# A change to a kernel

A Trainium2 kernel in Tile. Each change is traced through the code before it is run; then its result is given, and at the end why.

## The inputs

From the reference program:

~~~python
D_MODEL = 1024
BATCH = 1
SEQ = 1024
DEPTH = 1
HEAD_DIM = 64
D_MIX = D_MODEL
RWKV_WIDTH = D_MIX // 2
ATTN_WIDTH = D_MIX - RWKV_WIDTH
RWKV_HEADS = RWKV_WIDTH // HEAD_DIM
ATTN_HEADS = ATTN_WIDTH // HEAD_DIM
W_LORA = max(32, int(round(1.8 * RWKV_WIDTH ** 0.5 / 32)) * 32)
A_LORA = max(32, int(round(1.8 * RWKV_WIDTH ** 0.5 / 32)) * 32)
G_LORA = max(32, int(round(0.6 * RWKV_WIDTH ** 0.8 / 32)) * 32)
RWKV_COLS = 3 * RWKV_WIDTH + W_LORA + A_LORA + G_LORA
ATTN_COLS = 3 * ATTN_WIDTH
PROJ_COLS = RWKV_COLS + ATTN_COLS
D_FF = -(-8 * D_MODEL // (3 * 128)) * 128
CONV_WIDTH = 3
ROPE_THETA = 500000.0
ROT_DIM = HEAD_DIM // 4
DILATED_PATTERNS = ((128, 1), (512, 4), (2048, 16))
ATTN_BLOCK = 128
NORM_EPS = 1e-6
GN_EPS = 64e-5
kernel_name = 'hymba_rwkv7_dilated_convffn'
_first_inputs = setup_inputs
_narrow_inputs = setup_inputs
~~~

The reference program's inputs, by name, type and shape:

~~~text
x: float32 [1, 1024, 1024]
mix_norm_gain: float32 [1, 1024]
w_in: float32 [1, 1024, 3232]
rwkv_shift_mix: float32 [1, 1696]
w0: float32 [1, 512]
w_lora_up: float32 [1, 32, 512]
a0: float32 [1, 512]
a_lora_up: float32 [1, 32, 512]
g_lora_up: float32 [1, 96, 512]
k_k: float32 [1, 512]
k_a: float32 [1, 512]
r_k: float32 [1, 8, 64]
ln_x_w: float32 [1, 512]
ln_x_b: float32 [1, 512]
attn_norm_gain: float32 [1, 512]
w_out: float32 [1, 1024, 1024]
ffn_norm_gain: float32 [1, 1024]
w_ffn_up: float32 [1, 1024, 5632]
ffn_conv_w: float32 [1, 3, 2816]
ffn_conv_b: float32 [1, 2816]
w_ffn_down: float32 [1, 2816, 1024]
final_norm_gain: float32 [1024]
~~~

## The kernel

This version passes the check below. Parts that the changes do not touch are left out, as marked.

~~~python
import bisect
import math
from contextlib import ExitStack
from itertools import product
import concourse.bass as bass
import concourse.tile as tile
from concourse import mybir
from concourse._compat import with_exitstack
F32 = mybir.dt.float32
F32R = mybir.dt.float32r
AF = mybir.ActivationFunctionType
ALU = mybir.AluOpType
AX = mybir.AxisListType
PSUM = bass.MemoryType.PSUM
DRAM = bass.MemoryType.DRAM
P = 128
S = 1024
D = 1024
# ... lines 19 to 23 left out
NCH = S // CH
D_FF = 2816
NF = D_FF // P
# ... lines 27 to 35 left out
for _name, _w in (
    ("mixg", 8), ("ffng", 8), ("sh_r", 4), ("sh_k", 4), ("sh_v", 4), ("sh_wa", 1), ("sh_g", 1),
    ("w0", 4), ("a0", 4), ("k_k", 4), ("k_a", 4), ("r_k", 4), ("ln_w", 4), ("ln_b", 4), ("attn_g", 8),
    ("cw0", NF), ("cw1", NF), ("cw2", NF), ("cb", NF),
# ... lines 40 to 45 left out
    return ap.bitcast(F32)
class Op:
    def __init__(self, how, fn, rank, after, bufs, lag, share):
        self.how, self.fn, self.rank, self.lag, self.share = how, fn, rank, lag, share
        self.eng = None
# ... lines 51 to 56 stand in the diff
    def free_at(self):
        return None if any(o.end is None for o in self.ops) else max(o.end for o in self.ops)
class Plan:
    HOP = {"PE": 0.25, "DVE": 0.2, "ACT": 0.25, "POOL": 0.2, "SP": 0.1}
    SAME = {"PE": 0.0, "DVE": 0.1, "ACT": 0.1, "POOL": 0.1, "SP": 0.0}
# ... lines 62 to 75 stand in the diff
        o.order = self.count
        o.wait = 0
        for d in o.after:
            if d.end is None:
                o.wait += 1
                d.users.append(o)
        if not o.wait:
            self._ready(o)
        return o
    def _ready(self, o):
        for eng in o.how:
            bisect.insort(self.todo.setdefault(eng, []), o, key=lambda x: (x.rank, x.order))
    def _start(self, o, eng):
# ... lines 89 to 94 stand in the diff
                k = new[b.ring] = new.get(b.ring, 0) + 1
                u, n = self.used[b.ring], self.rings[b.ring]
                if len(u) + k > n:
                    f = u[len(u) + k - 1 - n].free_at() if k <= n else None
                    if f is None:
# ... lines 100 to 102 left out
    def _cools(self, o, s):
        if s > max((d.end for d in o.after), default=0.0) + self.PATIENCE:
            return False
        t = s + o.how["PE"]
        w = t - self.WINDOW
        return sum(max(0.0, b - max(a, w)) * f for a, b, f in [*self.last, (s, t, o.share)]) < self.ACTIVE * self.WINDOW
    def run(self, until=None):
        until = list(until) if until is not None else None
        while any(self.todo.values()):
# ... lines 112 to 114 left out
            for eng, ops in self.todo.items():
                got = [(s, i) for i, o in enumerate(ops[:80]) if (s := self._start(o, eng)) is not None]
# ... lines 117 to 121 left out
                if eng == "PE" and ops[i].share < 0.7 and self._cools(ops[i], s):
                    s, i = next(((s, i) for s, i in got if ops[i].share > 0.7), got[0])
                if best is None or s + ops[i].how[eng] * (len(ops[i].how) > 1) < best[0]:
                    best = s + ops[i].how[eng] * (len(ops[i].how) > 1), s, eng, i
# ... lines 126 to 128 left out
            for e in o.how:
                self.todo[e].remove(o)
            for b in o.bufs:
                if b.t is None:
                    b.t = b.make()
                    self.used[b.ring].append(b)
            o.fn(eng) if len(o.how) > 1 else o.fn()
# ... lines 136 to 141 stand in the diff
                self.moved = max(self.moved, self.free[eng] + 0.6) + o.lag
                o.end = self.moved + 0.9
            for u in o.users:
                u.wait -= 1
                if not u.wait:
# ... lines 147 to 152 left out
def planned_layer(ctx: ExitStack, tc: tile.TileContext, a, out):
    nc = tc.nc
    x_d, w_in, w_out = a["x"], a["w_in"], a["w_out"]
    w_up, w_down = a["w_up"], a["w_down"]
    ps = ctx.enter_context(tc.tile_pool(name="ps", bufs=2, space=PSUM))
    dr = ctx.enter_context(tc.tile_pool(name="dr", bufs=1, space=DRAM))
    cp = ctx.enter_context(tc.tile_pool(name="cp", bufs=1))
    st = ctx.enter_context(tc.tile_pool(name="st", bufs=2))
    plan = Plan()
    chain = {}
# ... lines 163 to 168 stand in the diff
    def ring2(tag, n, shape, pool):
        new = ring(tag, n, shape, pool)
        return new, lambda name: plan.buf(tag, lambda: pool.tile(shape, F32R, tag=tag, name=name, bufs=n))
    turns = []
# ... lines 173 to 178 stand in the diff
            return pool.tile([P, 512], F32, tag=tag, name=name)
        return plan.buf("t", make)
    def pe(us):
        return {PE: us}
    def dve(n, k=1):
        return {DVE: k * (0.07 + n / 960)}
    def act(n):
        return {ACT: 0.05 + n / 1200}
    def either(n):
        return {**act(n), **dve(n)}
    def pool(us):
        return {POOL: us}
    LOW = {DVE: 1.14, POOL: 2.3}
    COPY = {ACT: 0.95, DVE: 0.6}
    def copy(eng, out, in_):
        if eng == ACT:
            nc.scalar.copy(out, in_)
        else:
            nc.vector.tensor_copy(out, in_)
# ... lines 198 to 206 left out
    def load(buf_, out, src, us, rank, after=(), more=()):
        return plan.op({SP: 0.5}, lambda: nc.sync.dma_start(out=out(), in_=src()), rank, after, [buf_, *more], us)
    def fetch(t, src, us, rank, after=()):
# ... lines 210 to 230 left out
    grow_out = plan.op(
        {SP: 0.5},
        lambda: nc.sync.dma_start(out=grow_d.rearrange("o (k p) -> p (o k)", p=P), in_=par[:, g_ : g_ + KD]), -150, [par_in],
        lag=1.0,
# ... lines 235 to 246 left out
    act_d = dr.tile([NF, P, S], F32, name="act_d")
# ... lines 248 to 251 left out
    def norm_turn(nm, g, src, gain, dst, R, jk_n, there=False):
        xs, done = [], []
        for i, (x_, after, bufs) in enumerate(src):
# ... lines 255 to 268 left out
        for k in range(KD):
# ... lines 270 to 278 left out
            o2 = plan.op(
                {DVE: 0.4},
                lambda pt=pt, hi=hi, lo=lo, by=by: nc.vector.scalar_tensor_tensor(
# ... lines 282 to 300 left out
    h_in = []
    with tc.tile_pool(name="xp", bufs=1) as xp:
# ... lines 303 to 313 left out
        cst2_in = fetch(pc_, a["consts2"], 0.55, -185, x_last)
# ... lines 315 to 317 left out
        def in_proj(cols, name, R, evacuate, after=None, Rw=None, twice=False, cut=1):
            raw, hi, lo = w_n(f"wr_{name}"), h_n(f"wh_{name}"), wl_n(f"wl_{name}")
# ... lines 320 to 335 left out
            o = chain["w"] = plan.op(COPY, lambda eng: copy(eng, parted(hi.t), wide()), Rw, ins, [raw, hi, lo])
            o2 = plan.op(
                pool(2.3), lambda: lower(POOL, parted(lo.t), wide(), parted(hi.t)), Rw, [o], [raw, hi, lo]
            )
            outs = []
            for n in range(2):
                acc = acc_n(f"pb_{name}_{n}")
                d, c = None, 1 if n else cut
                for q, k in product(range(c), range(KD)):
                    w = 512 // c
                    ts_, cs = slice(n * 512 + q * w, n * 512 + (q + 1) * w), slice(q * w, (q + 1) * w)
                    def step(k=k, acc=acc, ts_=ts_, cs=cs):
                        nc.tensor.matmul(acc.t[:m, cs], hi.t[:, k, :m], hT_hi[k][:, ts_], start=(k == 0), stop=False)
                        nc.tensor.matmul(acc.t[:m, cs], hi.t[:, k, :m], hT_lo[k][:, ts_], start=False, stop=False)
# ... lines 350 to 356 stand in the diff
        def shift_mix(sh, dst, R, name, bufs=()):
            carry = st.tile([P, 1], F32, name=f"carry_{name}", bufs=1)
            def evacuate(n, acc, m, d):
                mu = par[:m, _off["sh_r"] + sh : _off["sh_r"] + sh + 1]
                c0 = n * 512
                def shifted():
                    t = dst()
                    nc.vector.scalar_tensor_tensor(
                        t[:m, c0 + 1 : c0 + 512], acc.t[:m, 0:511], mu, t[:m, c0 + 1 : c0 + 512], ALU.mult, ALU.add
                    )
                    if n:
                        nc.vector.scalar_tensor_tensor(
                            t[:m, 512:513], carry[:m], mu, t[:m, 512:513], ALU.mult, ALU.add
                        )
                    else:
                        nc.vector.tensor_copy(carry[:m], acc.t[:m, 511:512])
                o = plan.op(
                    {ACT: 0.57, DVE: 0.66},
                    lambda eng: scaled(eng, dst()[:m, c0 : c0 + 512], acc.t[:m], omm[:m, sh : sh + 1]), R, [d, par_in],
# ... lines 376 to 403 left out
        xg = pa_.tile([P, 2, S], F32R, name="xg")
# ... lines 405 to 407 left out
        o = plan.op({DVE: 0.67}, lambda: nc.vector.tensor_scalar(zg.t[gr], zg.t[gr], 0.5, 0.5, ALU.mult, ALU.add), -197, [o], [zg])
        o = plan.op(COPY, lambda eng: copy(eng, xg[gr, 0], zg.t[gr]), -197, [o], [zg])
        xg_in = plan.op(LOW, lambda eng: lower(eng, xg[gr, 1], zg.t[gr], xg[gr, 0]), -197, [o], [zg])
        o = load(glr, lambda: glr.t[gr, 0:RW], lambda: a["g_lora"], 0.6, -183, x_last)
        o = plan.op(either(512), lambda eng: copy(eng, gl[gr, 0], glr.t[gr, 0:RW]), -183, [o], [glr])
        gl_in = plan.op(
            {DVE: 0.6, POOL: 1.2}, lambda eng: lower(eng, gl[gr, 1], glr.t[gr, 0:RW], gl[gr, 0]), -183, [o], [glr]
        )
        prep_out = []
        def gate(ft, R):
            t, fs = tmp_n(f"gs{ft}"), slice(ft * P, (ft + 1) * P)
            done = []
            for n in range(2):
                pg = t_new(f"pg{ft}_{n}")
# ... lines 422 to 428 stand in the diff
    pb_ = prep_pools.enter_context(tc.tile_pool(name="prepB", bufs=1))
    pend = cp.tile([P, NFT, NCH], F32, name="pend")
    krv_n = {nm: ring(nm, 2, [P, S], pb_) for nm in "krv"}
    cum_n, tha_n, kk_n = ring("cum", 2, [P, S], pb_), ring("tha", 2, [P, S], pb_), ring("kk", 2, [P, S], pb_)
# ... lines 433 to 436 left out
    bones_in = plan.op({DVE: 0.2}, lambda: nc.vector.tensor_copy(bones_r, bones), -180, [cst2_in])
    def prep(ft):
        R = -190 + 10 * ft
# ... lines 440 to 446 left out
        gate(ft, R)
        cum, dec, tha, kk = cum_n(f"cum{ft}"), dec_n(f"dec{ft}"), tha_n(f"tha{ft}"), kk_n(f"kk{ft}")
        def lora_up(which, dst):
            done = []
            for n in range(2):
                pl = t_new(f"pl{ft}_{which}_{n}")
                def go(n=n, pl=pl):
                    nc.tensor.matmul(pl.t, lwh[:, which, fs], xwa[:, hs[n]], start=True, stop=False)
                    nc.tensor.matmul(pl.t, lwl[:, which, fs], xwa[:, hs[n]], start=False, stop=True)
                def tanh(n=n, pl=pl):
                    b = 4 * which + ft
                    nc.scalar.activation(dst.t[:, hs[n]], pl.t, AF.Tanh, bias=hp[:, b : b + 1], scale=0.5)
                o = plan.op(pe(0.43), go, R, [xwa_in, lw_in], [pl, dst])
                done.append(plan.op({ACT: 0.6}, tanh, R, [o, par_in], [pl, dst]))
            return done
        w_in_ = lora_up(0, cum)
        o = plan.op({DVE: 0.67}, lambda: nc.vector.tensor_scalar(cum.t, cum.t, 0.5, 0.5, ALU.mult, ALU.add), R, w_in_, [cum])
        def scans():
# ... lines 465 to 471 stand in the diff
        prep_out.append(pend_in)
        pinv = cum
        p_in = plan.op({ACT: 1.0}, lambda: nc.scalar.activation(cum.t, cum.t, AF.Exp, scale=DECAY_C), R, [d_in], [cum])
        a_in = lora_up(1, tha)
# ... lines 476 to 485 left out
        rnb_in = plan.op(
            either(1024),
            lambda eng: copy(eng, rnb.t.rearrange("p i (e d) -> p (i e) d", d=HD), rn[:, :, None].broadcast_to([P, 16, HD])),
# ... lines 489 to 500 left out
        ar, bk = par_n(f"par{ft}"), pbk_n(f"pbk{ft}")
# ... lines 502 to 511 left out
        o2 = plan.op(
            {DVE: 1.14}, stt(lambda: bk.t[:, :, 0], lambda: cv(kk.t), 0.5, lambda: cv(cum.t), ALU.mult, ALU.mult), R,
            [o, p_in], [bk, kk, cum],
        )
# ... lines 516 to 528 left out
        done = []
# ... lines 530 to 551 left out
    def attn_in(j, after=None):
        R = 200 + j
        def evacuate(n, acc, m, d):
            spl = spl_n(f"spl{j}_{n}")
            def put(eng):
# ... lines 557 to 566 left out
    NQ, QC, NP = S // P, P // CH, 8 * P // CH
# ... lines 568 to 571 left out
    pch = left.enter_context(tc.tile_pool(name="pch", bufs=1, space=PSUM))
    pxt = left.enter_context(tc.tile_pool(name="pxt", bufs=2, space=PSUM))
    rf = right.enter_context(tc.tile_pool(name="rf", bufs=1, side="right"))
    pzu, pzs = pch.tile([P, 512], F32, name="pzu"), pch.tile([P, 512], F32, name="pzs")
# ... lines 576 to 588 left out
    def unit(q):
        qs = slice(q * P, (q + 1) * P)
        q2 = slice(q * 2 * P, (q + 1) * 2 * P)
        RB, RC, RD, RF = 50 + q, 45 + q, 30 + q, 75 + q
        ar, bk, vt = ar_n(f"AR{q}"), bk_n(f"BK{q}"), v_n(f"v{q}")
        loads = [
            load(
                b, lambda b=b: b.t.rearrange("p (f c) a t -> p f (c a t)", f=NFT),
                lambda src=src: src[:, :, q2].rearrange("f p t -> p f t"), 1.5, RB,
            )
            for b, src in ((bk, bk_d), (ar, ar_d))
        ]
        vload = load(vt, lambda: vt.t, lambda: v_d[:, :, qs].rearrange("f p t -> p f t"), 0.8, RB)
        gm, uv, bkt = gm_n(f"Gm{q}"), uv_n(f"UV{q}"), bkt_n(f"BKt{q}")
        masked = []
        for c in range(QC):
            pg = [t_new(f"pgm{q}_{c}_{e}") for e in range(2)]
            def grams(c=c, pg=pg):
                for ft in range(NFT):
                    for e in range(2):
                        nc.tensor.matmul(
                            pg[e].t[:, ft * P : (ft + 1) * P],
                            bk.t[ers[e], ft * QC + c].rearrange("p a t -> p (a t)"),
# ... lines 612 to 618 stand in the diff
                        gm.t[:, c].rearrange("p (f e) t -> p f e t", e=2)[:, :, e, :],
                        pg[e].t.rearrange("p (f t) -> p f t", t=P),
                        gmask[:, None, :].broadcast_to([P, NFT, P]),
                    )
                masked.append(plan.op(dve(512), mask, RB, [g], [pg[e], gm]))
        def g3():
            return gm.t.rearrange("p c h t -> p (c h) t")
# ... lines 626 to 628 left out
        stored = [
            load(gm, lambda b=b: md[b].rearrange("q s t -> s q t"), lambda b=b: g3()[blocks[b], :, blocks[b]], 0.4, RC, masked)
            for b in range(2)
        ]
        zero = [plan.op(pool(1.0), lambda: nc.gpsimd.memset(uv.t[0:64], 0.0), RB, (), [uv])]
        vtr = t_new(f"pv{q}")
        def turn_v():
# ... lines 636 to 638 left out
        vput = [
# ... lines 640 to 644 left out
        bput = []
# ... lines 646 to 663 left out
        prev = [
# ... lines 665 to 673 left out
        for k in range(1, 31):
# ... lines 675 to 682 left out
            def add(k=k, r=r, t3=t3):
                nc.vector.tensor_tensor(mp.t[:, 0:r, k + 1 :], mp.t[:, 0:r, k + 1 :], t3(), ALU.add)
            us = 0.07 + r * n / 960
            prev = [plan.op({DVE: us}, mul, RC, prev, [mk, mp, tmp])]
            prev = [plan.op({DVE: us}, add, RC, prev, [mp, tmp])]
# ... lines 688 to 694 left out
        inv = inv_n(f"inv{q}")
        o = load(inv, lambda: inv.t[64:96], lambda: mdo[0].rearrange("q s t -> s q t"), 0.4, RC, back)
        tr = plan.op(
            dve(512),
            lambda: nc.vector.transpose(
                inv.t[0:32].rearrange("p q t -> p (q t)"), inv.t[64:96].rearrange("p q t -> p (q t)")
            ),
            RC, [o], [inv],
        )
        put = [
            load(gm, lambda b=b: g3()[blocks[b], :, blocks[b]], lambda b=b: mdo[b].rearrange("q s t -> s q t"), 0.4, RC, back)
            for b in range(2)
        ]
        pt = t_new(f"pd{q}")
        def low1():
            for j in range(NP):
                nc.tensor.matmul(
                    pt.t[32:64, j * 32 : (j + 1) * 32], g3()[0:32, j, 32:64], inv.t[0:32, j, :], start=True, stop=True
                )
        def low2():
            for j in range(NP):
# ... lines 716 to 726 stand in the diff
        )
        yt = y_n(f"Y{q}")
        ys = []
        for c in range(QC):
            cc = q * QC + c
            old, last = chain.get("state"), cc == NCH - 1
            o = None
            if cc:
                def zmm(c=c, old=old):
                    for ft in range(NFT):
                        nc.tensor.matmul(
# ... lines 738 to 761 stand in the diff
                        nc.tensor.matmul(
                            pzs[ers[h % 2], hss[h // 2]], bkt.t[:, c, hss[h]], uv.t[:, c, hss[h]], start=True, stop=True
                        )
# ... lines 765 to 778 stand in the diff
                            how,
                            lambda e=e, on=on, new=new, sp_=sp_, sm_=sm_: on.tensor_add(
                                new[ers[e], :, hss[e]], sm_.t[ers[e]], sp_.t[ers[e]]
                            ),
                            cc, [o, o2], [sm_, sp_],
                        )
                        for e, (how, on) in enumerate(((dve(256), nc.vector), (pool(0.65), nc.gpsimd)))
                    ]
                else:
                    chain["S"] = chain["Sm"] = [
                        plan.op(
                            dve(256),
# ... lines 791 to 797 stand in the diff
                chain["state"] = new
            def ymm(c=c, cc=cc):
                for h in range(8):
# ... lines 801 to 810 stand in the diff
        yg, yb, yj = yg_n(f"yg{q}"), yb_n(f"yb{q}"), yg_n(f"sq{q}")
        def over(t):
            return t[:, :, None].broadcast_to([P, 8, HD])
        def mean():
            nc.vector.tensor_reduce(stat.t[:, 0:8], yt.t, AX.X, ALU.add)
            nc.vector.tensor_scalar_mul(stat.t[:, 0:8], stat.t[:, 0:8], 1.0 / HD)
        o = plan.op({DVE: 0.8}, mean, RF, ys, [yt, stat])
        o = plan.op(pool(1.0), lambda: nc.gpsimd.tensor_tensor(yt.t, yt.t, over(stat.t[:, 0:8]), ALU.subtract), RF, [o], [yt, stat])
        o = plan.op(act(512), lambda: nc.scalar.activation(yj.t.rearrange("p f t -> p (f t)"), yt.t.rearrange("p h d -> p (h d)"), AF.Square), RF, [o], [yt, yj])
        o = plan.op({DVE: 0.6}, lambda: nc.vector.tensor_reduce(stat.t[:, 8:16], yj.t.rearrange("p f (e d) -> p (f e) d", d=HD), AX.X, ALU.add), RF, [o], [yj, stat])
        o = plan.op(pool(1.9), lambda: rstd(stat.t[:, 16:24], stat.t[:, 8:16], HD, GN_EPS), RF, [o], [stat])
        o = plan.op(pool(1.0), lambda: nc.gpsimd.tensor_tensor(yt.t, yt.t, over(stat.t[:, 16:24]), ALU.mult), RF, [o], [yt, stat])
# ... lines 823 to 850 left out
    for half_ in range(2):
# ... lines 852 to 857 left out
        for h0 in (0, 8):
# ... lines 859 to 861 left out
            after = [cols_out[j][half_] for j in range(h0 // 2, h0 // 2 + 4)]
            got = []
            for i in range(2):
                lo, hi = slice(i * 8, i * 8 + 8), slice(8 - i * 8, 16 - i * 8)
# ... lines 866 to 876 left out
            for i in range(2):
                lo = slice(i * 8, i * 8 + 8)
# ... lines 879 to 883 left out
    def attention():
        pa = att.enter_context(tc.tile_pool(name="pa", bufs=1, space=PSUM, reuse_waits="tile"))
        pxa = att.enter_context(tc.tile_pool(name="pxa", bufs=3, space=PSUM, reuse_waits="tile"))
        ap_ = att.enter_context(tc.tile_pool(name="ap", bufs=1, reuse_waits="tile"))
# ... lines 888 to 891 left out
        raw_n = ring("qkv", 2, [P, S], ap_)
# ... lines 893 to 898 left out
        ya_n, sml_n = lambda name: plan.buf("o2", lambda: ap_.tile([64, 512], F32, tag="o2", name=name, bufs=2)), ring("asml", 3, [P, 12], ap_)
        def head_operands(h, R):
            qd, kv, (q1, q2, k1) = raw_n(f"qd{h}"), raw_n(f"kv{h}"), [ops_n[t](f"{t}_{h}") for t in ("q1", "q2", "k1")]
            vhl, den = vhl_n(f"vhl{h}"), den_n(f"den{h}")
            qin = [load(qd, lambda b=b: qd.t[b : b + 64], lambda: heads[h], 0.73, R) for b in (0, 64)]
            kin, vin = [
                load(
                    kv, lambda b=b: kv.t[b : b + 64], lambda b=b: heads[8 + h + b // 8], 0.73, R,
# ... lines 907 to 910 left out
            a1 = plan.op(COPY, lambda eng: copy(eng, q1.t, qd.t), R, qin, [qd, q1, q2])
            a2 = plan.op(
                pool(2.3), lambda: nc.gpsimd.tensor_tensor(q2.t, qd.t, f32(q1.t), ALU.subtract), R, [a1], [qd, q1, q2]
            )
            b1 = plan.op(COPY, lambda eng: copy(eng, k1.t[0:64], kv.t[0:64]), R, [kin], [kv, k1])
            b2 = plan.op(
                pool(2.3), lambda: nc.gpsimd.tensor_tensor(k1.t[64:128], kv.t[0:64], f32(k1.t)[0:64], ALU.subtract), R,
                [b1], [kv, k1],
            )
            pt = t_new(f"pav{h}")
            def turn_v():
                for j in range(8):
                    nc.tensor.transpose(
                        pt.t[:, j * HD : (j + 1) * HD], kv.t[64:128, j * P : (j + 1) * P], ident[64:128, 64:128]
# ... lines 925 to 931 stand in the diff
                lambda: nc.vector.tensor_tensor(vhl.t[:, :, 1, :], v3(), f32(vhl.t)[:, :, 0, :], ALU.subtract),
                R, [c1], [pt, vhl],
            )
            return (q1, q2, k1, vhl, den), [a1, a2, b1, b2], [c1, c2]
        def scores(h, i, ops, R):
            (q1, q2, k1, vhl, den), qk_in, _ = ops
            L = (i + 1) * P
            sm, mx = s_n(f"sm{h}_{i}"), mx_n(f"mx{h}_{i}")
            o = None
            for x, n0 in enumerate(range(0, L, 512)):
                n1 = min(L, n0 + 512)
                pb = t_new(f"psc{h}_{i}_{n0}")
                def prod(pb=pb, n0=n0, n1=n1):
                    qs = slice(i * P, (i + 1) * P)
                    nc.tensor.matmul(pb.t[:, : n1 - n0], q1.t[:, qs], k1.t[:, n0:n1], start=True, stop=False)
                    nc.tensor.matmul(pb.t[:, : n1 - n0], q2.t[:, qs], k1.t[:, n0:n1], start=False, stop=True)
                def masked(pb=pb, n0=n0, n1=n1, x=x):
                    nc.vector.tensor_tensor_reduce(
# ... lines 950 to 956 stand in the diff
                nc.scalar.activation(
                    sm.t[:, :L], sm.t[:, :L], AF.Exp, bias=mx.t[:, x : x + 1], scale=-1.0, accum_out=den.t[:, i : i + 1]
                )
            o = plan.op({ACT: act(L)[ACT] + 0.23}, expd, R, [o], [sm, mx, den])
            return sm, o
        def turn(h, i, row, pts, R):
            sm, o = row
            cs = slice((i % 2) * P, (i % 2) * P + P)
            for x in range(i // 4 + 1):
                nk = min(4, i + 1 - 4 * x)
                pt, (ph, pl, done) = t_new(f"ppt{h}_{i}_{x}"), pts[x]
                def go(x=x, nk=nk, pt=pt):
                    for y in range(nk):
                        kb = 4 * x + y
                        nc.tensor.transpose(pt.t[:, y * P : (y + 1) * P], sm.t[:, kb * P : (kb + 1) * P], ident)
                def p3(nk=nk, pt=pt):
                    return pt.t.rearrange("p (y q) -> p y q", q=P)[:, :nk]
                o1 = plan.op(pe(0.109 * nk), go, R, [o], [sm, pt, ph, pl])
# ... lines 975 to 977 left out
                o3 = plan.op(
                    dve(nk * P),
                    lambda ph=ph, pl=pl, p3=p3, nk=nk: nc.vector.tensor_tensor(
                        pl.t[:, :nk, cs], p3(), f32(ph.t)[:, :nk, cs], ALU.subtract
                    ),
                    R, [o2], [pt, ph, pl],
                )
                done += [o2, o3]
        def weighted(po, j, pts, ops, prev, R):
            vhl = ops[0][3]
            for x, (ph, pl, done) in enumerate(pts):
                kbs = range(4 * x, min(4 * x + 4, 2 * j + 2))
                def go(x=x, ph=ph, pl=pl, kbs=kbs):
                    o_ = po.t[:, (j % 2) * 256 : (j % 2) * 256 + 256]
                    for kb in kbs:
                        c0 = P if kb == 2 * j + 1 else 0
                        lhsT = vhl.t[:, kb].rearrange("p x d -> p (x d)")
                        for t, p_ in enumerate((ph, pl)):
                            nc.tensor.matmul(
# ... lines 997 to 1003 stand in the diff
            o2, ot, sml = o2_n(f"o2_{h}_{g}"), ot_n(f"ot{h}_{g}"), sml_n(f"sml{h}_{g}")
            ya = ya_n(f"ya{h}_{g}")
            pt, py = t_new(f"pot{h}_{g}"), t_new(f"pyo{h}_{g}")
            def over(v):
# ... lines 1008 to 1013 left out
            def share(x):
# ... lines 1015 to 1019 left out
            def root():
                nc.gpsimd.tensor_scalar(sml.t[:, 8:12], sml.t[:, 4:8], 1.0 / HD, None, ALU.mult)
                nc.gpsimd.tensor_tensor(sml.t[:, 8:12], sml.t[:, 8:12], sml.t[:, 0:4], ALU.add)
# ... lines 1023 to 1045 left out
        for h in range(8):
            R0 = 100 + 8 * h
            ops = head_operands(h, R0 - 4)
            pts, po, o, exps = [], None, None, []
            for i in range(8):
# ... lines 1051 to 1055 left out
                if i % 2:
                    if i % 4 == 1:
                        po = po_n(f"po{h}_{i}")
# ... lines 1059 to 1063 left out
    def split_w(raw, lo, hi, src, R, queued=True):
        o = load(raw, lambda: src[0](raw.t), lambda: src[1], 1.46, R, [chain.get(raw.ring)] if queued else ())
        o = plan.op(COPY, lambda eng: copy(eng, hi.t, raw.t), R, [o], [raw, hi])
        o2 = plan.op(pool(2.3), lambda: lower(POOL, lo.t, raw.t, hi.t), R, [o], [raw, lo, hi])
        chain[raw.ring] = o2
        return [o, o2]
    def out_proj(xpool, wop, wop0, pacc):
        acc_n = ring("oacc", 2, [P, 512], pacc)
        x_n = ring("x1", 3, [P, D], xpool)
        raw_n = ring("wor", 2, [P, D], wop0)
# ... lines 1074 to 1083 left out
        for part, src in enumerate((yrw_d, yat_d)):
            for i in range(8):
# ... lines 1086 to 1102 left out
                for n in range(2):
                    acc, ns = acc_n(f"po{part}_{i}_{n}"), slice(n * 512, (n + 1) * 512)
                    def step(k, yl=yl, yh=yh, acc=acc, ns=ns, part=part):
                        hi, lo = yh.t[:, k], yl.t[:, k]
# ... lines 1107 to 1133 left out
        o2 = plan.op(TT, lambda eng: lower(eng, lo.t, src_.t[:, cs], hi.t), R, [o], [src_, hi, lo, *bufs])
        return hi, lo, [o, o2]
    def norm2(hpool, tmpn):
# ... lines 1137 to 1147 left out
        for q in range(4):
# ... lines 1149 to 1178 left out
            def parts(nm, src, after, bufs, how):
                hi, lo = [t[:, :, qs] for t in quad[nm]]
# ... lines 1181 to 1215 left out
    def mixer():
        raw_n, ap_h, ap_l, sp_h, sp_l, s3_n, g_n, val_n, ga_n = [None] * 9
# ... lines 1218 to 1220 left out
        def product(bank, sides, start, R, after, keep=()):
            (hi, lo, ready), mov = sides
            d = None
            for j in range(4):
                m_hi, m_lo, m_in = mov[j]
                def step(j=j, m_hi=m_hi, m_lo=m_lo):
# ... lines 1227 to 1234 left out
        def pools(at, gp):
            nonlocal raw_n, ap_h, ap_l, sp_h, sp_l, s3_n, g_n, val_n, ga_n
            low_, late_, last_ = lambda: at["low"], lambda: at["late"], lambda: at["last"]
            raw_n = over_pools("uraw", [low_, low_, late_, late_], [P, D], F32)
            ap_h, ap_l = [over_pools(nm, [low_, low_, late_, late_], [P, 512], F32R) for nm in ("aph", "apl")]
# ... lines 1240 to 1259 left out
        def up(f, gate=()):
# ... lines 1261 to 1284 left out
            def add(out_, x_, bank, after, bufs):
                return plan.op(
                    {DVE: 0.69}, lambda: nc.vector.tensor_tensor(half_of(*out_), half_of(*x_), four(bank), ALU.add), R, after,
                    [bank, *bufs],
                )
# ... lines 1290 to 1301 left out
            c12 = add((g, 1), (g, 1), c3, [u2, p3], [g])
# ... lines 1303 to 1307 left out
            for x in (1, 2):
                o = plan.op(
                    {DVE: 1.28},
                    lambda x=x: nc.vector.scalar_tensor_tensor(
                        ga.t[:, x:], g.t[:, : S - x], pc(f"cw{2 - x}", f), ga.t[:, x:], ALU.mult, ALU.add
# ... lines 1313 to 1315 left out
            o = plan.op({ACT: 1.06}, lambda: nc.scalar.activation(ga.t, ga.t, AF.Silu), R, [o], [ga])
            o = plan.op(
                {DVE: 1.22, POOL: 2.4}, lambda eng: either_of(eng).tensor_mul(ga.t, ga.t, val.t), R, [o, c21, c22], [ga, val]
            )
            return load(ga, lambda: act_d[f], lambda: ga.t, 1.46, R, [o])
        return quad, pools, begin, up, (lambda: (raw_n, ap_h, ap_l))
    G = 3
    def operand(f, R, acts, raw_n, halves):
        out_ = []
        for nm, src_, after, (dh_n, dl_n) in zip(
            "aw", (act_d[f], w_down[f * P : (f + 1) * P, :]), ([acts[f]], []), halves
        ):
            raw = raw_n(f"r{nm}{f}")
            o = load(raw, lambda raw=raw: raw.t, lambda src_=src_: src_, 1.46, R, after)
            out_ += [split_half(raw, 512 * x, dh_n(f"{nm}h{f}_{x}"), dl_n(f"{nm}l{f}_{x}"), R, [o], []) for x in range(2)]
        return out_
    def down(acts, early, dp, pacc):
        xr_n = ring("dx", 8, [P, D], dp)
        raw_n, dh_n, dl_n = ring("draw", 4, [P, D], dp), ring("dh", 24, [P, 512], dp, F32R), ring("dl", 24, [P, 512], dp, F32R)
# ... lines 1335 to 1374 left out
        for gi, fs in enumerate(groups):
            R = 601 + 2 * gi
            ops = [operand(f, R, acts, raw_n, [(dh_n, dl_n)] * 2) if f else early for f in fs]
            if gi == 1:
                fg_in = plan.op({SP: 0.5}, lambda: nc.sync.dma_start(out=fg, in_=a["fgain"].broadcast_to([P, D])), 990, lag=1.5)
            for i in range(8):
                ts_ = slice((i % 4) * P, (i % 4) * P + P)
                for n in range(2):
# ... lines 1383 to 1385 left out
                    for j, o4 in enumerate(ops):
                        (ah, al, a_in), (wh, wl, w_in_) = o4[i // 4], o4[2 + n]
                        def step(j=j, ah=ah, al=al, wh=wh, wl=wl, ts_=ts_, pd=pd, n_=len(ops)):
# ... lines 1389 to 1407 left out
    pacc_ = outp.enter_context(tc.tile_pool(name="pacc", bufs=2, space=PSUM, side="right", reuse_waits="tile"))
    xpool = outp.enter_context(tc.tile_pool(name="xpool", bufs=1, side="right", reuse_waits="tile"))
    wop = outp.enter_context(tc.tile_pool(name="wop", bufs=1, side="right", reuse_waits="tile"))
    wop0 = wop0_.enter_context(tc.tile_pool(name="wop0", bufs=1, side="right", reuse_waits="tile"))
    wo_in = out_proj(xpool, wop, wop0, pacc_)
    plan.run([o for os_ in (*heads_out, x1_mid, *wo_in) for o in os_])
    wop0_.close()
    att.close()
    low, up_left, up_right, at = ExitStack(), ExitStack(), ExitStack(), {}
    at["low"] = low.enter_context(tc.tile_pool(name="rawp", bufs=1, reuse_waits="tile"))
    pup = up_left.enter_context(tc.tile_pool(name="pup", bufs=1, space=PSUM, reuse_waits="tile"))
    hp2 = up_left.enter_context(tc.tile_pool(name="hp2", bufs=1, reuse_waits="tile"))
    tmpn_ = ExitStack()
    pxn = tmpn_.enter_context(tc.tile_pool(name="pxn", bufs=2, space=PSUM, reuse_waits="tile"))
# ... lines 1422 to 1436 left out
    at["ps1"] = up_right.enter_context(tc.tile_pool(name="ps1", bufs=1, space=PSUM, side="right", reuse_waits="tile"))
    at["late"] = up_right.enter_context(tc.tile_pool(name="late", bufs=1, side="right", reuse_waits="tile"))
    begin(1)
    operands_in = [o for m in quad.values() for o in m[0][2]]
    acts = [up(0, operands_in)]
    plan.run(operands_in)
    tmpn_.close()
    at["last"] = up_right.enter_context(tc.tile_pool(name="last", bufs=1, side="right", reuse_waits="tile"))
    at["ps2"] = up_right.enter_context(tc.tile_pool(name="ps2", bufs=1, space=PSUM, side="right", reuse_waits="tile"))
    acts += [up(f) for f in range(1, NF)]
    raw_n, ap_h, ap_l = early_rings()
    dw_h, dw_l = ring("dwh", 2, [P, 512], dlow, F32R), ring("dwl", 2, [P, 512], dlow, F32R)
    early = operand(0, 600, acts, raw_n, [(ap_h, ap_l), (dw_h, dw_l)])
    plan.run([*acts, *(o for e_ in early for o in e_[2])])
    up_right.close()
    up_left.close()
    dn_ = ExitStack()
    pdn = dn_.enter_context(tc.tile_pool(name="pdn", bufs=6, space=PSUM, reuse_waits="tile"))
    dp = dn_.enter_context(tc.tile_pool(name="dp", bufs=1, side="right", reuse_waits="tile"))
    down(acts, early, dp, pdn)
# ... lines 1457 to 1477 left out
def host_arrays(np, x, mix_norm_gain, w_in, rwkv_shift_mix, w0, w_lora_up, a0, a_lora_up, g_lora_up, k_k, k_a, r_k,
# ... lines 1479 to 1511 left out
    inv = (f(500000.0) ** (-np.arange(8, dtype=f) * f(2.0) / f(16.0))).astype(f)
# ... lines 1513 to 1525 left out
~~~

## The check

Each version is built for the chip and then run in the instruction-level simulator with its race detector on. The run must end, and the outputs must be finite and agree with the reference within bounds. A version can fail by a data race, a semaphore race, a deadlock, NaN or inf, wrong values, a read of memory that it has not written, or a refusal by the build. The simulator fills memory that was never written with NaN and refuses most reads of bytes that still belong to an earlier tile. Tile gives a tile its slot at its first write; tiles of one tag take their slots in the order in which the code first writes them, while other ready work may be reordered; a deadlock over slots is found when the kernel is built.

## Change 1, to the kernel above

~~~diff
--- before.py
+++ after.py
@@ -51,6 +51,7 @@
         self.after = [x for x in after if x is not None]
         self.bufs, self.users = bufs, []
         self.start = self.end = None
+        self.psum = False
 class Buf:
     def __init__(self, ring, make):
         self.ring, self.make, self.t, self.ops = ring, make, None, []
@@ -62,14 +63,17 @@
     WINDOW, ACTIVE, PATIENCE = 2.5, 0.55, 4.0
     def __init__(self):
         self.free, self.todo, self.rings, self.used, self.count = {}, {}, {}, {}, 0
-        self.moved, self.last = 0.0, []
+        self.moved, self.last, self.port, self.banks = 0.0, [], 0.0, set()
     def ring(self, name, n):
         self.rings[name] = n
         self.used[name] = []
+    def shares(self, o, eng):
+        return eng == "POOL" or eng == "DVE" and not o.psum and not any(b.ring in self.banks for b in o.bufs)
     def buf(self, ring, make):
         return Buf(ring, make)
-    def op(self, how, fn, rank, after=(), bufs=(), lag=0.0, share=1.0):
+    def op(self, how, fn, rank, after=(), bufs=(), lag=0.0, share=1.0, psum=False):
         o = Op(how, fn, rank, after, list(dict.fromkeys(bufs)), lag, share)
+        o.psum = psum
         for b in o.bufs:
             b.ops.append(o)
         self.count += 1
@@ -89,6 +93,8 @@
         t = self.free.get(eng, 0.0)
         for d in o.after:
             t = max(t, d.end + (self.SAME if d.eng == eng else self.HOP)[d.eng])
+        if self.shares(o, eng):
+            t = max(t, self.port)
         new = {}
         for b in o.bufs:
             if b.t is None:
@@ -136,6 +142,8 @@
             o.eng, o.start = eng, s
             self.free[eng] = s + o.how[eng]
             o.end = self.free[eng] + o.lag
+            if self.shares(o, eng):
+                self.port = max(self.port, self.free[eng])
             if eng == "PE":
                 self.last = [*self.last, (s, o.end, o.share)][-12:]
             if eng == "SP":
@@ -163,6 +171,8 @@
     PE, DVE, ACT, POOL, SP = "PE", "DVE", "ACT", "POOL", "SP"
     def ring(tag, n, shape, pool, dtype=F32):
         plan.ring(tag, n)
+        if pool.space == PSUM:
+            plan.banks.add(tag)
         def new(name):
             return plan.buf(tag, lambda: pool.tile(shape, dtype, tag=tag, name=name, bufs=n))
         return new
@@ -173,6 +183,7 @@
     def t_ring(*pools):
         turns[:] = pools
         plan.ring("t", len(pools))
+        plan.banks.add("t")
     def t_new(name):
         def make():
             pool, tag = turns[len(plan.used["t"]) % len(turns)]
@@ -350,7 +361,7 @@
                         nc.tensor.matmul(acc.t[:m, cs], lo.t[:, k, :m], hT_hi[k][:, ts_], start=False, stop=(k == KD - 1))
                     quarters = range(ts_.start // 256, ts_.stop // 256)
                     d = plan.op(
-                        pe(0.642 / c), step, R, [o, o2, d, after, *(x for g in quarters for x in h_in[g][k])], [hi, lo, acc]
+                        pe(0.69 / c), step, R, [o, o2, d, after, *(x for g in quarters for x in h_in[g][k])], [hi, lo, acc]
                     )
                 outs.append(evacuate(n, acc, m, d))
             return outs
@@ -422,7 +433,7 @@
                 def go(n=n, pg=pg):
                     for j, (wi, xi) in enumerate(((0, 0), (0, 1), (1, 0))):
                         nc.tensor.matmul(pg.t, gl[gr, wi, fs], xg[gr, xi, hs[n]], start=(j == 0), stop=(j == 2))
-                o = plan.op(pe(0.642), go, R, [xg_in, gl_in], [pg, t])
+                o = plan.op(pe(0.69), go, R, [xg_in, gl_in], [pg, t])
                 done.append(plan.op(either(512), lambda eng, n=n, pg=pg: copy(eng, t.t[:, hs[n]], pg.t), R, [o], [pg, t]))
             prep_out.append(load(t, lambda: gate_d[ft], lambda: t.t, 1.46, R, done))
         plan.run([o for os_ in sum(h_in, []) for o in os_])
@@ -465,7 +476,7 @@
             for i in range(4):
                 cs = cum.t[:, i * 256 : (i + 1) * 256]
                 nc.vector.tensor_tensor_scan(cs, scmask, cs, 0.0, ALU.mult, ALU.add)
-        o = plan.op({DVE: 1.35}, scans, R, [o, cst2_in], [cum])
+        o = plan.op({DVE: 4.5}, scans, R, [o, cst2_in], [cum])
         z = plan.op(pool(0.2), lambda: nc.gpsimd.memset(dec.t[:, :, 0:1], 1.0), R, (), [dec])
         d_in = plan.op({ACT: 1.0}, lambda: nc.scalar.activation(dec.t[:, :, 1:], cv(cum.t), AF.Exp, scale=-DECAY_C), R, [o, z], [cum, dec])
         pend_in = plan.op(pool(0.2), lambda: nc.gpsimd.tensor_copy(pend[:, ft], dec.t[:, :, CH]), R, [d_in], [dec])
@@ -612,7 +623,7 @@
                             ar.t[ers[e], ft * QC + c].rearrange("p a t -> p (a t)"),
                             start=True, stop=True,
                         )
-            g = plan.op(pe(1.74), grams, RB, loads, [bk, ar, *pg, gm], share=0.45)
+            g = plan.op(pe(1.1), grams, RB, loads, [bk, ar, *pg, gm], share=0.45)
             for e in range(2):
                 def mask(c=c, e=e, pg=pg):
                     nc.vector.tensor_mul(
@@ -716,11 +727,11 @@
                 nc.tensor.matmul(
                     pt.t[0:32, j * 32 : (j + 1) * 32], inv.t[32:64, j, :], g3()[32:64, j, 32:64], start=True, stop=True
                 )
-        o = plan.op(pe(0.43), low1, RD, [tr], [gm, inv, pt], share=0.1)
+        o = plan.op(pe(1.12), low1, RD, [tr], [gm, inv, pt], share=0.1)
         o = plan.op(
             either(512), lambda eng: copy(eng, inv.t[32:64].rearrange("p q t -> p (q t)"), pt.t[32:64]), RD, [o], [pt, inv]
         )
-        o = plan.op(pe(0.93), low2, RD, [o, *put], [gm, inv, pt], share=0.1)
+        o = plan.op(pe(1.12), low2, RD, [o, *put], [gm, inv, pt], share=0.1)
         solved = plan.op(
             either(512), lambda eng: copy(eng, g3()[0:32, :, 32:64], pt.t[0:32].rearrange("p (q t) -> p q t", t=32)),
             RD, [o], [pt, gm],
@@ -738,24 +749,25 @@
                             pzu[:, ft * P : (ft + 1) * P], ar.t[:, ft * QC + c].rearrange("p a t -> p (a t)"), old[:, ft],
                             start=ft == 0, stop=False,
                         )
-                o = plan.op(pe(0.87), zmm, cc, [*chain["S"], loads[1], chain["Y"]], [ar])
+                o = plan.op(pe(1.06), zmm, cc, [*chain["S"], loads[1], chain["Y"]], [ar])
             def keys(c=c, cc=cc):
                 for h in range(8):
                     nc.tensor.matmul(
                         pzu[0:64, hss[h]], gm.t[:, c, h, 0:64], uv.t[:, c, hss[h]], start=cc == 0 and h == 0, stop=h == 7
                     )
-            o = plan.op(pe(0.89), keys, cc, [o, *zero, *vput, *put, solved], [gm, uv])
+            o = plan.op(pe(1.07), keys, cc, [o, *zero, *vput, *put, solved], [gm, uv])
             zs = zss[cc % 2]
             o = plan.op(
-                either(512), lambda eng, zs=zs: copy(eng, zs[0:64], pzu[0:64]), cc, [o, chain.get(("U", cc % 2))]
+                either(512), lambda eng, zs=zs: copy(eng, zs[0:64], pzu[0:64]), cc, [o, chain.get(("U", cc % 2))],
+                psum=True,
             )
             def umm(c=c, zs=zs):
                 for h in range(8):
                     nc.tensor.matmul(
                         pzu[0:64, hss[h]], gm.t[:, c, h, 0:64], zs[:, hss[h]], start=h == 0, stop=h == 7
                     )
-            o = chain["U", cc % 2] = plan.op(pe(0.89), umm, cc, [o, solved], [gm])
-            u = plan.op(either(512), lambda eng, c=c: copy(eng, uv.t[0:64, c], pzu[0:64]), cc, [o], [uv])
+            o = chain["U", cc % 2] = plan.op(pe(1.07), umm, cc, [o, solved], [gm])
+            u = plan.op(either(512), lambda eng, c=c: copy(eng, uv.t[0:64, c], pzu[0:64]), cc, [o], [uv], psum=True)
             if not last:
                 def smm(c=c):
                     for h in range(8):
@@ -765,14 +777,14 @@
                 new = states[cc % 3]
                 pe_ = pend[:, :, cc : cc + 1].broadcast_to([P, NFT, HD])
                 inc = pzs[:, 0:256].rearrange("p (f d) -> p f d", d=HD)
-                o = plan.op(pe(0.62), smm, cc, [u, bput[c], *chain.get("Sm", ())], [bkt, uv])
+                o = plan.op(pe(0.53), smm, cc, [u, bput[c], *chain.get("Sm", ())], [bkt, uv])
                 if cc:
                     sp_, sm_ = sp_n(f"sp{cc}"), sm_n(f"sm{cc}")
                     def decay(sp_=sp_, old=old, pe_=pe_):
                         for e in range(2):
                             nc.gpsimd.tensor_mul(sp_.t[ers[e]], old[ers[e], :, hss[e]], pe_[ers[e]])
                     o2 = plan.op(pool(1.15), decay, cc, chain["S"], [sp_])
-                    o = plan.op(dve(256), lambda sm_=sm_, inc=inc, pe_=pe_: nc.vector.tensor_mul(sm_.t, inc, pe_), cc, [o], [sm_])
+                    o = plan.op(dve(256), lambda sm_=sm_, inc=inc, pe_=pe_: nc.vector.tensor_mul(sm_.t, inc, pe_), cc, [o], [sm_], psum=True)
                     chain["Sm"] = [o]
                     chain["S"] = [
                         plan.op(
@@ -791,7 +803,7 @@
                             lambda e=e, new=new, inc=inc, pe_=pe_: nc.vector.tensor_mul(
                                 new[ers[e], :, hss[e]], inc[ers[e]], pe_[ers[e]]
                             ),
-                            cc, [o],
+                            cc, [o], psum=True,
                         )
                         for e in range(2)
                     ]
@@ -801,10 +813,10 @@
                     nc.tensor.matmul(
                         pzu[64:128, hss[h]], gm.t[:, c, h, 64:128], uv.t[:, c, hss[h]], start=cc == 0 and h == 0, stop=h == 7
                     )
-            o = plan.op(pe(0.39), ymm, cc, [u], [gm, uv], share=0.35)
+            o = plan.op(pe(1.05), ymm, cc, [u], [gm, uv], share=0.35)
             o = chain["Y"] = plan.op(
                 either(512), lambda eng, c=c: copy(eng, yt.t[ers[c]].rearrange("p h d -> p (h d)"), pzu[64:128]), cc,
-                [o], [yt],
+                [o], [yt], psum=True,
             )
             ys.append(o)
         stat = stat_n(f"stat{q}")
@@ -925,7 +937,7 @@
                     )
             def v3():
                 return pt.t.rearrange("p (g d) -> p g d", d=HD)
-            o = plan.op(pe(0.45), turn_v, R, [vin], [kv, pt, vhl])
+            o = plan.op(pe(0.6), turn_v, R, [vin], [kv, pt, vhl])
             c1 = plan.op(either(512), lambda eng: copy(eng, vhl.t[:, :, 0, :], v3()), R, [o], [pt, vhl])
             c2 = plan.op(
                 dve(512),
@@ -950,7 +962,7 @@
                         sm.t[:, n0:n1], pb.t[:, : n1 - n0], amask.t[:, S - L + n0 : S - L + n1], -1.0,
                         mx.t[:, x - 1 : x] if x else 3.0e38, ALU.add, ALU.min, mx.t[:, x : x + 1],
                     )
-                o2 = plan.op(pe((n1 - n0) * 2 / 2400), prod, R, qk_in, [q1, q2, k1, pb, sm, mx])
+                o2 = plan.op(pe(0.06 + (n1 - n0) / 1250), prod, R, qk_in, [q1, q2, k1, pb, sm, mx])
                 o = plan.op(dve(n1 - n0), masked, R, [o2, o, mask_in], [pb, sm, mx, amask])
             def expd():
                 x = (L - 1) // 512
@@ -997,7 +1009,7 @@
                                 o_[:, c0:], lhsT, p_.t[:, kb % 4, c0:], start=(kb == 0 and t == 0),
                                 stop=(kb == 2 * j + 1 and t == 1),
                             )
-                prev = plan.op(pe(0.214 * len(kbs) - 0.05), go, R, [*done, *ops[2], prev], [po, ph, pl, vhl])
+                prev = plan.op(pe(0.24 * len(kbs) - 0.02), go, R, [*done, *ops[2], prev], [po, ph, pl, vhl])
             return prev
         def finish(h, g, po, ops, o, exps, R):
             den = ops[0][4]
~~~

### Trace

1. The diff, hunk by hunk.
- `Op.__init__`: new attribute `self.psum = False`.
- `Plan.__init__`: new `self.port = 0.0`, `self.banks = set()`; new method `shares(o, eng)`; `op()` takes `psum=False` and stores it.
- `_start`: modelled start is raised to `self.port` when `shares` holds.
- `run`: `self.port` advances to `self.free[eng]` when `shares` holds.
- `ring`: reads `pool.space`, adds PSUM tags to `plan.banks`.
- `t_ring`: adds `"t"` to `plan.banks`.
- Cost edits: `in_proj` 0.642→0.69, `gate` 0.642→0.69, `scans` 1.35→4.5, `grams` 1.74→1.1, `low1`/`low2` →1.12, `zmm` 1.06, `keys`/`umm` 1.07, `smm` 0.53, `ymm` 1.05, `turn_v` 0.6, `prod`, `weighted`.
- `psum=True` on five ops: three read `pzu`, two read `inc` (in `pzs`).
No instruction, operand, shape, pool, tag, `bufs`, `after` list or `start`/`stop` flag changes. Only the order in which `o.fn` is called changes. No manual semaphore appears in the printed lines.

2. Do the new Python lines raise at build? `o.psum` is set in `__init__` and again in `op()`. `self.banks` exists before any `ring` call, since `plan = Plan()` precedes it. `shares` parses as `POOL or (DVE and not psum and not any(...))`, and every `Buf` has `.ring`. `pool.space` is a new attribute read. Pools are made with `space=PSUM`, so the name is plausible, but the pool class is not printed and the Trainium skill does not say. `over_pools` passes lambdas as pools (`low_ = lambda: at["low"]`). Its body is left out, so whether it reaches `ring` cannot be seen. The diff adds no bank entry for it. A missed entry only marks a DVE op as sharing, which shifts modelled time.

3. Can the planner stall on the new term? `t = max(t, self.port)` gives a finite float and never `None`. The `None` path stays the ring test: `f = u[len(u) + k - 1 - n].free_at() if k <= n else None`. The port only delays a start; it removes no candidate from `got`. Sample: a POOL op `pool(2.3)` at s=10.0 sets `port` to 12.3. An SBUF-only DVE op ready at 10.5 starts at 12.3. A `psum=True` copy still starts at 10.5. A `COPY` op now tends to go to ACT, as 10.5+0.95 is below 12.3+0.6.

4. Can a new order exhaust a ring? A buffer is made at `b.t = b.make()` only when the buffer n places earlier has `free_at()` set, meaning every op registered on it has been emitted. With a ring of 2, buffer 2 needs buffer 0 wholly emitted, buffer 3 needs buffer 1. Tile's slot wait therefore points backwards in program order. Some producers also list downstream buffers: `prod` holds `[q1, q2, k1, pb, sm, mx]`, `grams` holds `[bk, ar, *pg, gm]`, `turn`'s `go` holds `[sm, pt, ph, pl]`. In these three a `t` bank is thus taken only when its evacuation target is obtainable too. This reservation does not depend on costs. One residue remains: a tile is made at reservation but first written later, and Tile gives slots at first write. A buffer reserved earlier but written later still has a free slot by the ring count, as at most n buffers are unfinished at once. The selection lines 112–128 are partly left out.

5. Does each reader still come after its writer in program order? `o.wait` counts unfinished `after` ops, and `_ready` fires only at zero. Every listed edge survives any costing. The suspicion lies with tiles outside `bufs`, such as `pzu`, `pzs`, `zss`, `states`, `pend`.

6. `pzu`, chunk by chunk. cc=0: `keys` h=0 has `start=True`, output partitions 0:64. The Trainium skill, "PSUM — Partial Sum Buffer", states that `first_mm` clears the bits of the whole bank on the quadrants written, here 0 and 1. Heads 1..7 then overwrite on disjoint columns. The `zs` copy follows `keys`, `umm` follows the copy, `u` follows `umm`, `ymm` follows `u`, and the Y copy follows `ymm`. cc=1: `zmm` writes all 128 partitions with `start=ft == 0` and waits on `chain["Y"]`, the previous Y copy, so it cannot be emitted ahead of that read. `keys` and `ymm` then accumulate on `zmm`'s result. `umm` h=0 clears quadrants 0 and 1 only, leaving 64:128 set for `ymm`. At the last chunk `smm` is skipped and the same chain holds. This is one linear chain, fixed by `after`, whatever `ymm`'s 1.05 does.

7. `pzs`. `smm` at cc waits on `chain.get("Sm")`, the readers of `inc` from cc−1: two muls at cc=0, one mul afterwards. The overwrite follows those reads. `smm` and `ymm` both hang on `u` and may swap. They write different tiles and only read `uv`, so either order gives the same data.

8. `zss` and `states`. The `zs` copy at cc waits on `chain.get(("U", cc % 2))`, the `umm` of cc−2 that read it. For `states[cc % 3]`: cc=3 writes slot 0, last read as `old` at cc=1 by `zmm` and `decay`. The write at cc=3 descends from `smm`(3), `u`(3), `zmm`(3), `chain["S"]`(2), whose adds wait on `o2` = `decay`(2) and so on `chain["S"]`(1), which waits on `decay`(1). The reuse is closed transitively.

9. `scans` at 4.5 delays `d_in`. `d_in` waits on `[o, z]`, `pend_in` on `d_in`, and `p_in`, which overwrites `cum`, waits on `[d_in]`. The `pend` readers in `unit` carry no edge to `pend_in`, and the loads of `bk`, `ar` and `vt` in `unit` have empty `after`. `prep_out.append(pend_in)` collects these ops; the line that consumes `prep_out` is left out. A `plan.run(until)` boundary on listed ops does not depend on costs, though which unlisted ops remain pending at a pool close does. The printed boundaries list the final users, such as `plan.run([... heads_out, x1_mid, *wo_in])` before `wop0_.close()` and `att.close()`.

10. Engine flips. Nearly all `either`/`COPY` ops run `nc.scalar.copy` or `nc.vector.tensor_copy`; both engines may read PSUM. None of the printed PSUM readers offers POOL, which the same page bars from PSUM. `LOW` ops and the op `gl_in` (DVE or POOL) read SBUF tiles such as `zg`, `xg`, `glr`. That page warns that two engines on one bank and quadrant collide, reads included. Tile serializes same-bank pairs of different engines within a tile, which covers `c1` on ACT beside `c2` on DVE in `pt`; `c2` also waits on `[c1]`. In `grams` the two row tiles write separate tiles `pg[0]`, `pg[1]`. `smm`'s matmuls use full-partition operands from one row tile. Values stay the same up to which engine makes the rounded high part, and the low part is always taken against the stored high part.

11. Weighing. No step reached a failure. The change reorders emission under unchanged edges, and Tile derives its waits from that order. The riskiest altered access is `zmm`'s overwrite of `pzu` against the Y copy, closed by `chain["Y"]` in its `after` list. Residual risks, all possible rather than certain: `pool.space` failing at build, an implicit order in left-out lines, or a slot cycle under the new order. The forecast is a pass.

Verdict before the run: it passes the check (chance of passing: 85 in 100).

### Result

The version deadlocked.

~~~text
DeadlockException: Deadlock detected!
Tile rv5_8691 (needed by I-8692, InstDMACopy from kernel.py::219) is waiting for a slot of tag 'uraw_1' of pool 'rawp' (bufs=1); all of that tag's slots are held by rg4_8412.
Tile a11h5_8631 (needed by I-8632, InstTensorCopy from kernel.py::1145) is waiting for a slot of tag 'aph_0' of pool 'rawp' (bufs=1); all of that tag's slots are held by ah0_0_8436.
If the tiles on a line above must be live at the same time, raise bufs= for their tag or give some of them another tag.
  line 1486, in kernel: with tile.TileContext(nc, schedule_with_timeline_sim=True) as tc:
~~~

## Trying a fix

The second line names the root. `ah0_0_8436` is the high half of act block 0 that `early = operand(0, 600, ...)` makes; it holds `aph_0`, and `a11h5_8631`, an operand of `up(5)`, waits for it. `early` waits only for `acts[0]`. Its later readers, in `down`, are registered after `plan.run([*acts, ...])`, so `free_at` calls `ah0_0` free once its split is emitted, while Tile keeps it until `down`. The new order, likely from `t = max(t, self.port)`, lets rank 600 in before `up(5)`. `rg4_8412`, blocking `rv5_8691` in `uraw_1`, likely has its readers queued behind the stalled copy I-8632. A repair must keep `early` off the shared rings until every `up` has finished with them. Waiting for all of `acts` supplies that without extra SBUF.

~~~diff
--- before.py
+++ after.py
@@ -1336,5 +1336,5 @@
         out_ = []
         for nm, src_, after, (dh_n, dl_n) in zip(
-            "aw", (act_d[f], w_down[f * P : (f + 1) * P, :]), ([acts[f]], []), halves
+            "aw", (act_d[f], w_down[f * P : (f + 1) * P, :]), ([acts[f]], []) if f else (acts, acts), halves
         ):
             raw = raw_n(f"r{nm}{f}")
~~~

With `f` equal to 0, both loads wait for all 22 entries of `acts`, so no `up` tile follows `ah0_0` or `ah0_1` in `aph`, and nothing waits on a tile held for `down`. `acts` never waits on `early`, so no cycle is added. No space is added. The risk is the ring position: the two halves must fall on the `low` slots, since `late` closes first, and the tile counts per `up` are left out. Another fault of the new order may also show. Chance of passing: 82 in 100.

The patched version passed the check.

The run confirms that holding both `early` loads behind all of `acts` removes the deadlock; the patched version was not run on a chip. The patch cures the fault for the check. It gives up the overlap of these loads with the last `up` work. The `w` load need not wait for `ah0_0`'s sake, since its halves use `dwh` and `dwl`; gating only the `a` load was not tested. The try's "A repair must keep `early` off the shared rings" is too strict: slots of their own for the `early` halves would also keep them from holding `aph`, at the cost of SBUF. That was not tested either. The lines in which `up` takes its `aph` tiles and the body of `over_pools` are left out, so the link from `a11h5_8631` to `up(5)` rests on the names in the message. `free_at` itself is unchanged.

## Why change 1 failed

The rule comes from the planner's code: `free_at` counts only the ops registered on a buffer so far, so the planner may hand on the slot of a ring buffer whose readers are registered after a `plan.run`, while Tile still holds it. Such a buffer needs a slot that no other tile takes before those readers, or an edge that keeps the tiles that would take its slot ahead of it. The `dwh` and `dwl` rings, with two slots each for the two halves of `w`, are of the first kind. The same lines stand in the passing kernel. No printed edge protected them, so likely only rank 600 and modelled timing did.

On a chip. The build stops while the instructions are being ordered, so no program exists and nothing reaches a chip.

The trace in hindsight. Step 4 went wrong at "Tile's slot wait therefore points backwards in program order." Its reading of `free_at()` as "every op registered on it has been emitted" holds, but it assumed that every reader is registered before its buffer is planned. Its claim "at most n buffers are unfinished at once" fails for the same reason.

No step followed the tail, where it shows: `early` draws on `raw_n, ap_h, ap_l = early_rings()`, and `down` reads it later through `if f else early`. Step 5 looked only at tiles outside `bufs`. Step 9 checked run boundaries for pool closes, not for buffers read across them. Its sentence "The printed boundaries list the final users" speaks of pools about to close and does not cover the `early` halves: `plan.run([*acts, *(o for e_ in early for o in e_[2])])` lists none of their readers in `down`, and they live on past it. The patched version leaves that boundary as it is and orders `early` behind `acts` instead. Step 11 named a slot cycle only as a residual. Step 1's "Only the order in which `o.fn` is called changes" is also false: the engine of an op that offers two can change too, as step 10 says.

To carry over. When a change alters the costs of a planner that frees a ring slot once its registered ops are emitted, list the ring buffers whose readers are registered after a `plan.run` boundary. Check that each has a slot that no other tile takes before those readers, or that an explicit edge, not rank or timing, keeps the tiles that would take its slot ahead of it.
